# A change to a kernel

A Trainium2 kernel in raw Bass. Each change is traced through the code before it is run; then its result is given, and at the end why.

## The inputs

From the reference program:

~~~python
D_MODEL = 2048
BATCH = 1
SEQ = 512
DEPTH = 1
HEAD_DIM = 128
MOBA_HEADS = 8
MOBA_WIDTH = MOBA_HEADS * HEAD_DIM
MOBA_BLOCK = 256
MOBA_TOPK = 3
MOBA_QROWS = 128
ROPE_THETA = 500000.0
ROPE_DIM = HEAD_DIM // 4
DN_HEADS = 8
DN_KEY_DIM = 128
DN_VAL_DIM = 128
DN_QK_WIDTH = DN_HEADS * DN_KEY_DIM
DN_V_WIDTH = DN_HEADS * DN_VAL_DIM
DN_CONV_WIDTH = 4
DN_CHUNK = 64
MOE_GROUPS = 4
MOE_EXPERTS_PER_GROUP = 8
MOE_EXPERTS = MOE_GROUPS * MOE_EXPERTS_PER_GROUP
MOE_TOPK = 2
MOE_FF = 512
MOE_ROWS = 128
NORM_EPS = 1e-6
N_MOD = 6
IN_SPLITS = (MOBA_WIDTH, MOBA_WIDTH, MOBA_WIDTH, 2 * DN_QK_WIDTH + DN_V_WIDTH, DN_V_WIDTH,
             DN_HEADS, DN_HEADS, D_MODEL, D_MODEL)
IN_WIDTH = 3 * MOBA_WIDTH + 2 * DN_QK_WIDTH + 2 * DN_V_WIDTH + 2 * DN_HEADS + 2 * D_MODEL
kernel_name = "hybrid_moba_gdn_hmoe_block"
~~~

The reference program's inputs, by name, type and shape:

~~~text
x: float32 [1, 512, 2048]
c: float32 [1, 2048]
positions: int32 [1, 512]
w_ada: float32 [1, 2048, 12288]
b_ada: float32 [1, 12288]
norm_mix_pre: float32 [1, 2048]
norm_mix_post: float32 [1, 2048]
norm_ffn_pre: float32 [1, 2048]
norm_ffn_post: float32 [1, 2048]
w_in: float32 [1, 2048, 11280]
conv_w: float32 [1, 4, 3072]
dn_a_log: float32 [1, 8]
dn_dt_bias: float32 [1, 8]
dn_out_norm: float32 [1, 128]
w_branch_moba: float32 [1, 1024, 2048]
w_branch_delta: float32 [1, 1024, 2048]
w_out: float32 [1, 2048, 2048]
router_group_w: float32 [1, 2048, 4]
router_group_b: float32 [1, 4]
router_expert_w: float32 [1, 2048, 32]
router_expert_b: float32 [1, 32]
expert_w_gate: float32 [1, 32, 2048, 512]
expert_w_up: float32 [1, 32, 2048, 512]
expert_w_down: float32 [1, 32, 512, 2048]
~~~

## The kernel

This version passes the check below. Parts that the changes do not touch are left out, as marked.

~~~python
from contextlib import ExitStack, contextmanager
import numpy as np
import concourse.bass as bass
from concourse import mybir
F32 = mybir.dt.float32
F32R = mybir.dt.float32r
I32 = mybir.dt.int32
ALU = mybir.AluOpType
ACT = mybir.ActivationFunctionType
AX = mybir.AxisListType.X
P = 128
SEQ = 512
D = 2048
ND = D // P
NT = SEQ // P
HD = 128
HEADS = 8
WIDTH = HEADS * HD
# ... lines 19 to 21 left out
CHUNK = 64
CONV = 4
GROUPS, PER_GROUP = 4, 8
EXPERTS = GROUPS * PER_GROUP
# ... lines 26 to 29 left out
COLS = 512
# ... lines 31 to 43 left out
(C_ID, C_ONES, C_CUM, C_TAIL, C_DEC, C_CAUSAL, C_RANK, C_ROT, C_LEV) = (0, 1, 2, 3, 4, 5, 6, 7, 8)
N_CONST = C_LEV + len(LEVELS)
def shape_constants():
# ... lines 47 to 61 left out
    planes = np.ascontiguousarray(c.transpose(1, 0, 2))
# ... lines 63 to 68 left out
    return planes, small
class Chain:
    def __init__(self, eng, sem):
        self.eng, self.sem, self.base, self.off = eng, sem, 0, 0
    def do(self, ins):
# ... lines 74 to 81 stand in the diff
    @contextmanager
    def loop(self, n, per):
        base, off = self.base, self.off
        with self.eng.Fori(0, n) as i:
            self.base, self.off = i * per + (base + off), 0
            yield i
            assert self.off == per, f"this loop signals {self.off} times a turn"
        self.base, self.off = base, off + n * per
class Carve:
    def __init__(self, *areas):
        self.areas = [[x, 0] for x in areas]
    def take(self, shape):
        n = int(np.prod(shape[1:]))
        for area in self.areas:
            x, at = area
            if at + n <= x.shape[1]:
                area[1] += n
                part = x[:, at:at + n]
                if len(shape) == 3:
# ... lines 101 to 106 stand in the diff
        starts = {}
        def sb(name, shape, dt=F32):
            starts[name] = -(-nc.sbuf_base // 32) * 32
            return ctx.enter_context(nc.sbuf_tensor(name, shape, dt))
# ... lines 111 to 114 left out
        proj_t = dram("proj_t", [18, NT, P, SEQ])
        proj_n = dram("proj_n", [NT, P, 4 * COLS])
        mod_rows = dram("mod_rows", [16, COLS])
        T_QA, T_KA, T_DN, T_GA, T_GB = 0, 2, 4, 10, 14
        planes = sb("planes", [P, N_CONST, P])
        small = sb("small", [P, 64])
        half_pi = sb("half_pi", [P, 1])
        eps = sb("eps", [P, 1])
# ... lines 123 to 125 left out
        conv_col = sb("conv_col", [P, CONV * 3 * HEADS])
# ... lines 127 to 135 left out
        area = sb("area", [P, 2 * ND, SEQ])
        area_r = rounded("area", [P, 2 * ND, SEQ])
        u_hi, u_lo = area_r[:, 0:ND, :], area_r[:, ND:2 * ND, :]
        area_1, area_2 = area[:, 0:ND, :], area[:, ND:2 * ND, :]
        stage = sb("stage", [P, 4, COLS])
        acc = sb("acc", [P, 2, COLS])
        x_all = sb("x_all", [P, NT, D])
# ... lines 143 to 158 left out
        ps = [ctx.enter_context(nc.psum_tensor(f"ps{i}", [P, 512], F32)) for i in range(8)]
        ident = planes[:, C_ID, :]
        ones = planes[:, C_ONES, :]
# ... lines 162 to 178 left out
        s_ev_a = sem("s_ev_a")
        s_ev_v = sem("s_ev_v")
# ... lines 181 to 187 left out
        s_dve = sem("s_dve")
        s_pool = sem("s_pool")
# ... lines 190 to 193 left out
        yb_t = dram("yb_t", [HEADS, P, SEQ])
        dtb_row = sb("dtb_row", [P, HEADS])
        alog_row = sb("alog_row", [P, HEADS])
        og_row = sb("og_row", [P, HD])
        dec_in = sb("dec_in", [P, 4, NT, HEADS])
        g_nat = sb("g_nat", [P, NT, HEADS])
        beta = sb("beta", [P, NT, HEADS])
        gcum = sb("gcum", [P, NT, HEADS])
# ... lines 202 to 231 stand in the diff
        s_conv = sem("s_conv")
        s_sig = sem("s_sig")
        s_silu = sem("s_silu")
        s_sq = sem("s_sq")
        s_ss = sem("s_ss")
        s_nroot = sem("s_nroot")
        s_unit = sem("s_unit")
        s_gb = sem("s_gb")
        s_gbc = sem("s_gbc")
        s_bbc = sem("s_bbc")
        s_eg = sem("s_eg")
        s_darg = sem("s_darg")
        s_dec = sem("s_dec")
        s_kb = sem("s_kb")
        s_gram = sem("s_gram")
        s_knat = sem("s_knat")
        s_vnat = sem("s_vnat")
        s_nt = sem("s_nt")
        s_qkt = sem("s_qkt")
        s_first = sem("s_first")
        s_kfac = sem("s_kfac")
        s_vb = sem("s_vb")
        s_inv1 = sem("s_inv1")
        s_inv1_out = sem("s_inv1_out")
        s_clev = sem("s_clev")
        s_xm = sem("s_xm")
        s_xc = sem("s_xc")
        s_corr = sem("s_corr")
        s_inv = sem("s_inv")
        s_uw = sem("s_uw")
        s_u = sem("s_u")
        s_w = sem("s_w")
        s_ws = sem("s_ws")
        s_vn = sem("s_vn")
        s_sd = sem("s_sd")
        s_state = sem("s_state")
        s_osq = sem("s_osq")
        s_oms = sem("s_oms")
        s_oroot = sem("s_oroot")
        s_zsig = sem("s_zsig")
        s_on = sem("s_on")
        s_ot = sem("s_ot")
        s_ot_out = sem("s_ot_out")
# ... lines 275 to 281 stand in the diff
            return x[:, :, bass.ds(h, 1)].broadcast_to([P, NT, HD])
        def plane(c):
            return planes[:, c:c + 1, :].broadcast_to([P, NT, P])
        PARTS = [
            (IN_DN, T_DN, 4, False, 12), (IN_DN + 4 * COLS, T_DN + 4, 2, False, None),
# ... lines 287 to 291 left out
        SCALE = HD ** -0.5
        at = Carve(area_1.rearrange("p a b -> p (a b)"), area_2.rearrange("p a b -> p (a b)"))
# ... lines 294 to 315 left out
        N_IN = sum(p[2] for p in PARTS)
# ... lines 317 to 341 left out
        NR = GROUPS + EXPERTS
# ... lines 343 to 444 left out
        def _(sp):
# ... lines 446 to 463 left out
            for col0, row0, n, natural, ada0 in PARTS:
                with sp.Fori(0, n) as c:
# ... lines 466 to 469 left out
                    if ada0 is not None:
                        for s in range(4):
# ... lines 472 to 474 left out
                            sp.dma_start(ada_ring[s].rearrange("p (t n) -> p t n", t=4),
                                         w_ada_v[:, 4 * s:4 * s + 4, bass.ds((c + ada0) * COLS, COLS)]).then_inc(s_ada_slot[s], 16)
# ... lines 477 to 482 left out
            def merge_slot(c, s):
                sp.wait_ge(s_used, (c + N_IN) * 4 + (s + 1))
                sp.dma_start(raw[s][:, :].rearrange("p (t n) -> p t n", t=4),
                             (w_moba, w_delta)[s // 2][:, 4 * (s % 2):4 * (s % 2) + 4, bass.ds(c * COLS, COLS)]).then_inc(s_slot[s], 16)
            for s in range(4):
# ... lines 488 to 493 stand in the diff
            with sp.Fori(0, HEADS // 2) as i:
                for par in range(2):
                    sp.wait_ge(s_av, i * 2 + (par + 1))
                    for dst, first in ((at_q[par], T_QA * 4), (at_k[par], T_KA * 4)):
                        sp.dma_start(dst, tq[bass.ds(i * 2 + (par + first), 1)].rearrange("a p n -> (a p) n")).then_inc(s_at_in[par], 16)
                    sp.dma_start(at_v[par], proj_n[:, :, bass.ds((i * 2 + par) * HD, HD)].rearrange("b p n -> p b n")).then_inc(s_at_in[par], 16)
            sp.wait_ge(s_ya, 16 * HEADS)
            sp.dma_start(area_2[:, 0:HEADS, :], ya_t.rearrange("h p n -> p h n")).then_inc(s_yl, 16)
            sp.dma_start(area_2[:, HEADS:2 * HEADS, :], yb_t.rearrange("h p n -> p h n")).then_inc(s_yl, 16)
            with sp.Fori(1, 4) as c:
# ... lines 504 to 561 left out
        def _(pool):
            done = ada_done = 0
            for col0, row0, n, natural, ada0 in PARTS:
                with pool.Fori(0, n) as c:
                    for b in range(4):
                        pool.wait_ge((s_ev_a, s_ev_v)[b // 2], (c + done) * 2 + (b % 2 + 3))
                        dst = (proj_n[b, :, bass.ds((c + row0) * COLS, COLS)] if natural else
                               proj_t[bass.ds(c + row0, 1), b].rearrange("a p n -> (a p) n"))
                        pool.dma_start(dst,
                                     stage[:, b, :]).then_inc(s_stored[b], 16)
                    if ada0 is not None:
                        pool.wait_ge(s_row, c + (ada_done + 2))
                        pool.dma_start(mod_rows[bass.ds(c + (ada0 - N_ADA1), 1), :], row_out[:, 0, :]).then_inc(s_row_out, 16)
                done += n
                if ada0 is not None:
                    ada_done += n
            for b in range(4):
                pool.wait_ge(s_stored[b], 16 * done)
# ... lines 580 to 603 stand in the diff
                pool.dma_start(ya_t[bass.ds(h, 1)].rearrange("a p n -> (a p) n"), at_o).then_inc(s_ya, 16)
            tg = proj_t.rearrange("c b p n -> (c b) p n")
            with pool.Fori(0, 4) as c:
                for b in range(4):
                    pool.wait_ge(s_merged, c * 4 + (b + 3))
                    for k, first in enumerate((T_GA * 4, T_GB * 4)):
                        pool.dma_start(gate_in[:, (b % 2) * 2 + k, :],
                                       tg[bass.ds(c * 4 + (b + first), 1)].rearrange("a p n -> (a p) n")).then_inc(s_gate[b % 2], 16)
# ... lines 612 to 673 left out
        def _(pe):
# ... lines 675 to 706 left out
            for col0, row0, n, natural, ada0 in PARTS:
                with pe.Fori(0, n) as c:
                    for s in range(4):
                        pe.wait_ge(s_lo, (c + done) * 4 + (s + 1))
                        for b in range(4):
                            if s == 0:
                                pe.wait_ge((s_ev_a, s_ev_v)[b // 2], (c + done) * 2 + (b % 2 + 1))
                            for t in range(4):
# ... lines 715 to 723 left out
                                else:
                                    mm = split3(pe, ps[b][:, :], hi[s % 2][:, part], w_lo[:, part],
# ... lines 726 to 737 left out
            for t in range(NT):
                pe.matmul(ps[5][:, t * HEADS:(t + 1) * HEADS], planes[:, C_CUM, :], g_nat[:, t, :], start=True, stop=True)
                mm = pe.matmul(ps[5][:, (NT + t) * HEADS:(NT + t + 1) * HEADS], planes[:, C_TAIL, :], g_nat[:, t, :], start=True, stop=True)
            mm.then_inc(s_prep_pe, 1)
            def per_tile(bank, lhs, rhs):
                for t in range(NT):
                    c = slice(t * P, (t + 1) * P)
                    mm = pe.matmul(bank[:, c], lhs[:, c], rhs if rhs.shape[1] == P else rhs[:, c], start=True, stop=True)
                return mm
            def per_tile_t(bank, x):
                for t in range(NT):
# ... lines 749 to 839 stand in the diff
                    h = i * 2 + par
                    pe.wait_ge(s_at_in[par], i * 48 + 48)
                    pe.wait_ge(s_pt_out, h * NT)
                    pe.nop(nofuse=True)
                    pe.matmul(ps[4][0:ROPE, :], planes[0:ROPE, C_ROT, 0:ROPE], at_q[par][0:ROPE, :], start=True, stop=True).then_inc(s_rot, 1)
                    pe.matmul(ps[5][0:ROPE, :], planes[0:ROPE, C_ROT, 0:ROPE], at_k[par][0:ROPE, :], start=True, stop=True).then_inc(s_rot, 1)
                    pe.wait_ge(s_roped, h * 2 + 2)
                    pe.wait_ge(s_av_out, h)
                    for m in range(NT):
                        pe.matmul(ps[m][:, 0:(m + 1) * P], at_q[par][:, m * P:(m + 1) * P], at_k[par][:, 0:(m + 1) * P],
# ... lines 850 to 855 left out
                    for k in range(NT):
                        pe.wait_ge(s_pt_out, h * NT + (k + 1))
                        mm = pe.matmul(ps[0][:, k * P:SEQ], at_v[par][:, k, :], prob_t[:, k, k * P:SEQ],
# ... lines 859 to 966 left out
        def _(act):
# ... lines 968 to 1007 left out
            for col0, row0, n, natural, ada0 in PARTS:
                with act.Fori(0, n) as c:
# ... lines 1010 to 1015 left out
                    if ada0 is not None:
                        act.wait_ge(s_mod, c + (N_ADA1 + ada_done + 1))
                        act.wait_ge(s_row_out, (c + ada_done) * 16)
                        act.copy(row_out[:, 0, :], ps[7][0:1, :]).then_inc(s_row, 1)
# ... lines 1020 to 1023 left out
            ch.link(act.activation(dec_in[:, 1, :, :], dec_in[:, 2, :, :], ACT.Exp))
            ch.link(act.activation(alog_row[:, :], alog_row[:, :], ACT.Exp))
            act.activation(dec_in[:, 2, :, :], dec_in[:, 1, :, :], ACT.Ln, bias=planes[:, C_ONES, 0:1]).then_inc(s_prep_a, 1)
            act.activation(beta[:, :, :], ba[:, :, 0:HEADS], ACT.Sigmoid).then_inc(s_prep_a, 1)
            act.wait_ge(s_prep_pe, 3)
            sums = ps[5][:, 0:2 * NT * HEADS].rearrange("p (a t h) -> p a t h", a=2, t=NT)
# ... lines 1030 to 1066 stand in the diff
                    act.wait_ge(s_pt, h)
                    act.activation(prob[:, m, 0:(m + 1) * P], ps[m][:, 0:(m + 1) * P], ACT.Exp, scale=SCALE,
                                   bias=at_max[:, m:m + 1], accum_out=at_sum[:, m:m + 1]).then_inc(s_exp, 1)
                act.wait_ge(s_pt, h + 1)
                for k in range(NT):
                    act.copy(prob_t[:, k, k * P:SEQ], ps[4 + k][:, k * P:SEQ]).then_inc(s_pt_out, 1)
                act.wait_ge(s_av, h + 3)
                act.wait_ge(s_ya, h * 16)
                act.copy(at_o, ps[0][:, :]).then_inc(s_av_out, 1)
# ... lines 1076 to 1154 left out
        def _(dve):
# ... lines 1156 to 1236 left out
            ch.link(dve.tensor_tensor(dec_in[:, 0, :, :], ba[:, :, HEADS:2 * HEADS],
                                      dtb_row[:, :].rearrange("p (a h) -> p a h", a=1).broadcast_to([P, NT, HEADS]), ALU.add))
            ch.link(dve.tensor_scalar(dec_in[:, 1, :, :], dec_in[:, 0, :, :], -1.0, None, ALU.mult))
            dve.tensor_tensor(dec_in[:, 2, :, :], dec_in[:, 0, :, :], dec_in[:, 1, :, :], ALU.min).then_inc(s_prep_v, 1)
            dve.wait_ge(s_prep_a, 8)
            ch.link(dve.scalar_tensor_tensor(dec_in[:, 3, :, :], dec_in[:, 0, :, :], 0.0, dec_in[:, 2, :, :], ALU.max, ALU.add))
            ch.link(dve.tensor_scalar(dec_in[:, 3, :, :], dec_in[:, 3, :, :], -1.0, None, ALU.mult))
            dve.tensor_tensor(g_nat[:, :, :], dec_in[:, 3, :, :],
# ... lines 1245 to 1336 stand in the diff
                    for n, x in enumerate((at_q[par], at_k[par])):
                        dve.wait_ge(s_rot, h * 2 + (n + 1))
                        ch.link(dve.tensor_tensor(rot[0:ROPE, :], ps[4 + n][0:ROPE, :], sin_t[:, :], ALU.mult))
                        if n == 0:
# ... lines 1341 to 1544 left out
    planes, small = shape_constants()
# ... lines 1546 to 1556 left out
~~~

## The check

Each version is built for the chip and then run in the instruction-level simulator with its race detector on. The run must end, and the outputs must be finite and agree with the reference within bounds. A version can fail by a data race, a semaphore race, a deadlock, NaN or inf, wrong values, a read of memory that it has not written, or a refusal by the build. The simulator fills memory that was never written with NaN and refuses most reads of bytes that still belong to an earlier tile.

## Change 1, to the kernel above

~~~diff
--- before.py
+++ after.py
@@ -74,8 +74,8 @@
         ins.then_inc(self.sem, 1)
         self.off += 1
         return ins
-    def sync(self):
-        self.eng.wait_ge(self.sem, self.base + self.off)
+    def sync(self, but=0):
+        self.eng.wait_ge(self.sem, self.base + (self.off - but))
     def link(self, ins):
         self.do(ins)
         self.sync()
@@ -101,6 +101,34 @@
                     part = part.rearrange("p (a b) -> p a b", a=shape[1])
                 return part
         raise ValueError("the areas are full")
+def count(i, k, n, par):
+    return i * (2 * k) + (2 * n + par + 1)
+class DeltaHead:
+    def __init__(self, mem, banks, xin, z_in):
+        self.tb, self.sb, self.xb = banks
+        self.xin = xin
+        self.z_in = z_in
+        self.cv = mem.take([P, 3, SEQ])
+        self.kb = mem.take([P, SEQ])
+        self.e_g = mem.take([P, SEQ])
+        self.q_dec = mem.take([P, SEQ])
+        self.dec = mem.take([P, SEQ])
+        self.n_t = mem.take([P, SEQ])
+        self.qk_t = mem.take([P, SEQ])
+        self.k_bg = mem.take([P, NT, HD])
+        self.k_tail = mem.take([P, NT, HD])
+        self.v_b = mem.take([P, NT, HD])
+        self.inv = mem.take([P, SEQ])
+        self.inv_t = mem.take([P, SEQ])
+        self.state = mem.take([P, HD])
+        self.v_new = mem.take([P, HD])
+        self.g_last = mem.take([P, SEQ // CHUNK])
+        self.o_ms = mem.take([P, NT])
+        self.sq = mem.take([P, 2, SEQ])
+        self.w_t, self.u_sol, self.x_sb = self.e_g, self.kb, self.dec
+        self.z_sig = self.k_bg
+        self.c_lev = [self.cv[:, 1, :], self.cv[:, 2, :]]
+        self.o_out = self.sq[:, 0, :]
 def build(nc, a, out, dram):
     ctx = ExitStack()
     with ctx:
@@ -202,30 +230,12 @@
         tail = sb("tail", [P, NT, HEADS])
         beta_g = sb("beta_g", [P, NT, HEADS])
         PAD = CONV - 1
-        dn = Carve(area_1.rearrange("p a b -> p (a b)"), area_2.rearrange("p a b -> p (a b)"))
-        xin = dn.take([P, 3, PAD + SEQ])
-        cv = dn.take([P, 3, SEQ])
-        kb = dn.take([P, SEQ])
-        e_g = dn.take([P, SEQ])
-        q_dec = dn.take([P, SEQ])
-        dec = dn.take([P, SEQ])
-        n_t = dn.take([P, SEQ])
-        qk_t = dn.take([P, SEQ])
-        k_bg = dn.take([P, NT, HD])
-        k_tail = dn.take([P, NT, HD])
-        v_b = dn.take([P, NT, HD])
-        inv = dn.take([P, SEQ])
-        inv_t = dn.take([P, SEQ])
-        z_in = dn.take([P, NT, HD])
-        state = dn.take([P, HD])
-        v_new = dn.take([P, HD])
-        g_last = dn.take([P, SEQ // CHUNK])
-        o_ms = dn.take([P, NT])
-        w_t, u_sol, x_sb = e_g, kb, dec
-        sq = dn.take([P, 2, SEQ])
-        z_sig = k_bg
-        c_lev = [cv[:, 1, :], cv[:, 2, :]]
-        o_sb = cv[:, 0, :]
+        dn = Carve(area_1.rearrange("p a b -> p (a b)"), area_2.rearrange("p a b -> p (a b)"),
+                   x_all[:, :, :].rearrange("p a b -> p (a b)"))
+        dn_xin = [dn.take([P, 3, PAD + SEQ]) for _ in range(2)]
+        dn_z = [dn.take([P, NT, HD]) for _ in range(2)]
+        dn_heads = [DeltaHead(dn, banks, dn_xin[par], dn_z[par])
+                    for par, banks in enumerate(((ps[4], ps[5], ps[6]), (ps[0], ps[1], ps[7])))]
         s_rows = sem("s_rows")
         s_dn_in = sem("s_dn_in")
         s_dn_z = sem("s_dn_z")
@@ -275,7 +285,6 @@
         s_yb = sem("s_yb")
         NL = len(LEVELS) - 1
         NC = SEQ // CHUNK
-        TB, SB_, XB = ps[4], ps[5], ps[6]
         def tiles(x):
             return x.rearrange("p (t c) -> p t c", t=NT)
         def column(x, h):
@@ -488,6 +497,16 @@
                 merge_slot(0, s)
             for b in range(4):
                 sp.wait_ge(s_stored[b], 16 * N_IN)
+            sp.wait_ge(s_pool, 1)
+            blocks = proj_t.rearrange("c b p n -> (c b) p n")[T_DN * 4:(T_DN + 6) * 4].rearrange("(j h) p n -> h p j n", j=3)
+            with sp.Fori(0, HEADS // 2) as i:
+                sp.wait_ge(s_silu, i * 6)
+                for par in range(2):
+                    sp.dma_start(dn_xin[par][:, :, PAD:PAD + SEQ],
+                                 blocks[bass.ds(i * 2 + par, 1)].rearrange("a p j n -> (a p) j n")).then_inc(s_dn_in, 16)
+                sp.wait_ge(s_on, i * 2)
+                for par in range(2):
+                    sp.dma_start(dn_z[par], proj_n[:, :, bass.ds((i * 2 + par) * HD + WIDTH, HD)].rearrange("b p n -> p b n")).then_inc(s_dn_z, 16)
             sp.wait_ge(s_ot_out, HEADS)
             sp.wait_ge(s_yb, 16 * HEADS)
             tq = proj_t.rearrange("c b p n -> (c b) p n")
@@ -580,24 +599,22 @@
             pool.dma_start(dtb_row[:, :], a["dn_dt_bias"].broadcast_to([P, HEADS])).then_inc(s_rows, 16)
             pool.dma_start(alog_row[:, :], a["dn_a_log"].broadcast_to([P, HEADS])).then_inc(s_rows, 16)
             pool.dma_start(og_row[:, :], a["dn_out_norm"].broadcast_to([P, HD])).then_inc(s_rows, 16)
-            pool.memset(xin[:, :, 0:PAD], 0.0).then_inc(s_pool, 1)
-            pool.wait_ge(s_pool, 1)
-            blocks = proj_t.rearrange("c b p n -> (c b) p n")[T_DN * 4:(T_DN + 6) * 4].rearrange("(j h) p n -> h p j n", j=3)
-            with pool.Fori(0, HEADS) as h:
-                pool.wait_ge(s_unit, h * 2)
-                pool.dma_start(xin[:, :, PAD:PAD + SEQ], blocks[bass.ds(h, 1)].rearrange("a p j n -> (a p) j n")).then_inc(s_dn_in, 16)
-                pool.wait_ge(s_on, h)
-                pool.dma_start(z_in[:, :, :], proj_n[:, :, bass.ds(h * HD + WIDTH, HD)].rearrange("b p n -> p b n")).then_inc(s_dn_z, 16)
+            for par in range(2):
+                ins = pool.memset(dn_xin[par][:, :, 0:PAD], 0.0)
+            ins.then_inc(s_pool, 1)
+            with pool.Fori(0, HEADS // 2) as i:
                 for n in range(NL):
-                    if n == 0:
-                        pool.wait_ge(s_vnat, h + 1)
-                        pool.wait_ge(s_gram, h * 2 + 2)
-                        pool.wait_ge(s_nt, h + 1)
-                    if n >= 2:
-                        pool.wait_ge(s_xm, h * NL + (n - 1))
-                    pool.tensor_tensor(tiles(c_lev[n % 2]), tiles(n_t[:, :]), plane(C_LEV + 1 + n), ALU.mult).then_inc(s_clev, 1)
-                pool.wait_ge(s_ot_out, h + 1)
-                pool.dma_start(yb_t[bass.ds(h, 1)].rearrange("a p n -> (a p) n"), o_sb).then_inc(s_yb, 16)
+                    for par, d in enumerate(dn_heads):
+                        if n == 0:
+                            pool.wait_ge(s_vnat, count(i, 1, 0, par))
+                            pool.wait_ge(s_gram, count(i, 2, 1, par))
+                            pool.wait_ge(s_nt, count(i, 1, 0, par))
+                        if n >= 2:
+                            pool.wait_ge(s_xm, count(i, NL, n - 2, par))
+                        pool.tensor_tensor(tiles(d.c_lev[n % 2]), tiles(d.n_t), plane(C_LEV + 1 + n), ALU.mult).then_inc(s_clev, 1)
+                for par, d in enumerate(dn_heads):
+                    pool.wait_ge(s_ot_out, count(i, 1, 0, par))
+                    pool.dma_start(yb_t[bass.ds(i * 2 + par, 1)].rearrange("a p n -> (a p) n"), d.o_out).then_inc(s_yb, 16)
             pool.wait_ge(s_yb, 16 * HEADS)
             with pool.Fori(0, HEADS) as h:
                 pool.wait_ge(s_av_out, h + 1)
@@ -749,91 +766,105 @@
                     c = slice(t * P, (t + 1) * P)
                     mm = pe.transpose(bank[:, c], x[:, c], ident)
                 return mm
-            def dn_norms(h):
-                for j, bank in ((1, TB), (0, SB_)):
-                    pe.wait_ge(s_sq, h * 2 + (2 - j))
-                    if j == 1:
-                        pe.wait_ge(s_state, h * NC)
-                        pe.wait_ge(s_on, h)
-                        pe.wait_ge(s_ot_out, h)
-                    pe.matmul(bank[:, :], ones, sq[:, j, :], start=True, stop=True).then_inc(s_ss, 1)
-            def dn_decay(h):
-                pe.wait_ge(s_gb, h + 1)
-                per_tile(XB, inv, planes[:, C_CUM, :]).then_inc(s_gbc, 1)
-                pe.wait_ge(s_nroot, h * 2 + 1)
-                per_tile(TB, inv_t, ident).then_inc(s_bbc, 1)
-            def dn_gram(h):
-                pe.wait_ge(s_kb, h + 1)
-                pe.wait_ge(s_nroot, h * 2 + 2)
-                per_tile(SB_, cv[:, 1, :], kb[:, :]).then_inc(s_gram, 1)
-                pe.wait_ge(s_unit, h * 2 + 2)
-                per_tile(TB, cv[:, 1, :], cv[:, 0, :]).then_inc(s_gram, 1)
-            def dn_naturals(h):
-                pe.wait_ge(s_darg, h + 1)
-                per_tile_t(XB, cv[:, 1, :]).then_inc(s_knat, 1)
-                pe.wait_ge(s_silu, h * 3 + 3)
-                pe.wait_ge(s_qkt, h + 1)
-                per_tile_t(TB, cv[:, 2, :]).then_inc(s_vnat, 1)
-                pe.wait_ge(s_first, h + 1)
-                per_tile_t(SB_, inv_t[:, :]).then_inc(s_inv1, 1)
-            def dn_level_x(h, n):
-                if n == 0:
-                    pe.wait_ge(s_inv1_out, h + 1)
-                    pe.wait_ge(s_kfac, h * 2 + 2)
-                else:
-                    pe.wait_ge(s_inv, h * (2 * NL - 1) + 2 * n)
-                pe.wait_ge(s_clev, h * NL + (n + 1))
-                per_tile(XB, c_lev[n % 2], inv[:, :]).then_inc(s_xm, 1)
-            def dn_level_corr(h, n):
-                pe.wait_ge(s_xc, h * NL + (n + 1))
-                if n == 0:
-                    pe.wait_ge(s_vb, h + 1)
-                mm = per_tile(TB, x_sb, inv_t[:, :])
-                if n < NL - 1:
-                    mm = per_tile(SB_, inv_t, x_sb[:, :])
-                mm.then_inc(s_corr, 1)
-            def dn_solve(h):
-                pe.wait_ge(s_inv, (h + 1) * (2 * NL - 1))
-                per_tile(TB, inv_t, v_b[:, :, :].rearrange("p t c -> p (t c)"))
-                per_tile(SB_, k_bg[:, :, :].rearrange("p t c -> p (t c)"), inv_t[:, :]).then_inc(s_uw, 1)
+            def dn_norms(i):
+                for n, j in enumerate((1, 0)):
+                    for par, d in enumerate(dn_heads):
+                        pe.wait_ge(s_sq, count(i, 2, n, par))
+                        if n == 0 and par == 0:
+                            pe.wait_ge(s_state, i * 2 * NC)
+                            pe.wait_ge(s_on, i * 2)
+                            pe.wait_ge(s_ot_out, i * 2)
+                        pe.matmul((d.sb, d.tb)[j][:, :], ones, d.sq[:, j, :], start=True, stop=True).then_inc(s_ss, 1)
+            def dn_decay(i):
+                for par, d in enumerate(dn_heads):
+                    pe.wait_ge(s_gb, count(i, 1, 0, par))
+                    per_tile(d.xb, d.inv, planes[:, C_CUM, :]).then_inc(s_gbc, 1)
+                for par, d in enumerate(dn_heads):
+                    pe.wait_ge(s_nroot, count(i, 2, 0, par))
+                    per_tile(d.tb, d.inv_t, ident).then_inc(s_bbc, 1)
+            def dn_gram(i):
+                for par, d in enumerate(dn_heads):
+                    pe.wait_ge(s_kb, count(i, 1, 0, par))
+                    pe.wait_ge(s_nroot, count(i, 2, 1, par))
+                    per_tile(d.sb, d.cv[:, 1, :], d.kb).then_inc(s_gram, 1)
+                for par, d in enumerate(dn_heads):
+                    pe.wait_ge(s_unit, count(i, 2, 1, par))
+                    per_tile(d.tb, d.cv[:, 1, :], d.cv[:, 0, :]).then_inc(s_gram, 1)
+            def dn_naturals(i):
+                for par, d in enumerate(dn_heads):
+                    pe.wait_ge(s_darg, count(i, 1, 0, par))
+                    per_tile_t(d.xb, d.cv[:, 1, :]).then_inc(s_knat, 1)
+                for par, d in enumerate(dn_heads):
+                    pe.wait_ge(s_silu, count(i, 3, 2, par))
+                    pe.wait_ge(s_qkt, count(i, 1, 0, par))
+                    per_tile_t(d.tb, d.cv[:, 2, :]).then_inc(s_vnat, 1)
+                for par, d in enumerate(dn_heads):
+                    pe.wait_ge(s_first, count(i, 1, 0, par))
+                    per_tile_t(d.sb, d.inv_t).then_inc(s_inv1, 1)
+            def dn_level(i, n):
+                for par, d in enumerate(dn_heads):
+                    if n == 0:
+                        pe.wait_ge(s_inv1_out, count(i, 1, 0, par))
+                        pe.wait_ge(s_kfac, count(i, 1, 0, par))
+                    else:
+                        pe.wait_ge(s_inv, count(i, NL, n - 1, par))
+                    pe.wait_ge(s_clev, count(i, NL, n, par))
+                    per_tile(d.xb, d.c_lev[n % 2], d.inv).then_inc(s_xm, 1)
+                for par, d in enumerate(dn_heads):
+                    pe.wait_ge(s_xc, count(i, NL, n, par))
+                    if n == 0:
+                        pe.wait_ge(s_vb, count(i, 1, 0, par))
+                    mm = per_tile(d.tb, d.x_sb, d.inv_t)
+                    if n < NL - 1:
+                        mm = per_tile(d.sb, d.inv_t, d.x_sb)
+                    mm.then_inc(s_corr, 1)
+            def dn_solve(i):
+                for par, d in enumerate(dn_heads):
+                    pe.wait_ge(s_inv, count(i, NL, NL - 1, par))
+                    per_tile(d.tb, d.inv_t, d.v_b.rearrange("p t c -> p (t c)"))
+                    per_tile(d.sb, d.k_bg.rearrange("p t c -> p (t c)"), d.inv_t).then_inc(s_uw, 1)
             def rows_of(c):
                 return slice((c % 2) * CHUNK, (c % 2 + 1) * CHUNK), c // 2
-            def dn_scan_w(h, c):
+            def dn_scan_w(i, c):
                 r, t = rows_of(c)
-                if c == 1:
-                    pe.wait_ge(s_w, h + 1)
-                pe.wait_ge(s_state, h * NC + c)
-                pe.nop(nofuse=True)
-                pe.matmul(XB[r, 0:HD], w_t[:, c * CHUNK:(c + 1) * CHUNK], state[:, :], start=True, stop=True).then_inc(s_ws, 1)
-            def dn_scan_o(h, c):
+                for par, d in enumerate(dn_heads):
+                    if c == 1:
+                        pe.wait_ge(s_w, count(i, 1, 0, par))
+                    pe.wait_ge(s_state, count(i, NC, c - 1, par))
+                    pe.nop(nofuse=True)
+                    pe.matmul(d.xb[r, 0:HD], d.w_t[:, c * CHUNK:(c + 1) * CHUNK], d.state, start=True, stop=True).then_inc(s_ws, 1)
+            def dn_scan_o(i, c):
                 r, t = rows_of(c)
-                vn = u_sol[r, t * HD:(t + 1) * HD] if c == 0 else v_new[r, :]
-                if c == 0:
-                    pe.wait_ge(s_u, h + 1)
-                    pe.wait_ge(s_w, h + 1)
-                else:
-                    pe.matmul(TB[r, t * HD:(t + 1) * HD], q_dec[:, c * CHUNK:(c + 1) * CHUNK], state[:, :], start=True, stop=False)
-                    pe.wait_ge(s_vn, h * (NC - 1) + c)
-                pe.nop(nofuse=True)
-                pe.matmul(TB[r, t * HD:(t + 1) * HD], qk_t[r, c * CHUNK:(c + 1) * CHUNK], vn, start=c == 0, stop=True)
-                pe.matmul(SB_[:, 0:HD], k_tail[r, t, :], vn, start=True, stop=True).then_inc(s_sd, 1)
-            def dn_out(h):
-                pe.wait_ge(s_on, h + 1)
-                per_tile_t(XB, o_sb).then_inc(s_ot, 1)
-            with pe.Fori(0, HEADS) as h:
-                dn_norms(h)
-                dn_decay(h)
-                dn_gram(h)
-                dn_naturals(h)
+                for par, d in enumerate(dn_heads):
+                    vn = d.u_sol[r, t * HD:(t + 1) * HD] if c == 0 else d.v_new[r, :]
+                    if c == 0:
+                        pe.wait_ge(s_u, count(i, 1, 0, par))
+                        pe.wait_ge(s_w, count(i, 1, 0, par))
+                    else:
+                        pe.matmul(d.tb[r, t * HD:(t + 1) * HD], d.q_dec[:, c * CHUNK:(c + 1) * CHUNK], d.state, start=True, stop=False)
+                        pe.wait_ge(s_vn, count(i, NC - 1, c - 1, par))
+                    pe.nop(nofuse=True)
+                    pe.matmul(d.tb[r, t * HD:(t + 1) * HD], d.qk_t[r, c * CHUNK:(c + 1) * CHUNK], vn, start=c == 0, stop=True)
+                    pe.matmul(d.sb[:, 0:HD], d.k_tail[r, t, :], vn, start=True, stop=True).then_inc(s_sd, 1)
+            def dn_out(i):
+                for par, d in enumerate(dn_heads):
+                    pe.wait_ge(s_on, count(i, 1, 0, par))
+                    per_tile_t(d.xb, d.o_out).then_inc(s_ot, 1)
+            pe.wait_ge(s_ev_a, 2 * N_IN + 2)
+            pe.wait_ge(s_ev_v, 2 * N_IN + 2)
+            with pe.Fori(0, HEADS // 2) as i:
+                dn_norms(i)
+                dn_decay(i)
+                dn_gram(i)
+                dn_naturals(i)
                 for n in range(NL):
-                    dn_level_x(h, n)
-                    dn_level_corr(h, n)
-                dn_solve(h)
+                    dn_level(i, n)
+                dn_solve(i)
                 for c in range(NC):
                     if c:
-                        dn_scan_w(h, c)
-                    dn_scan_o(h, c)
-                dn_out(h)
+                        dn_scan_w(i, c)
+                    dn_scan_o(i, c)
+                dn_out(i)
             pe.sem_inc(s_av, 2)
             with pe.Fori(0, HEADS // 2) as i:
                 for par in range(2):
@@ -1030,37 +1061,50 @@
             ch.do(act.copy(gcum[:, :, :], sums[:, 0]))
             ch.do(act.activation(beta_g[:, :, :], sums[:, 0], ACT.Exp))
             act.activation(tail[:, :, :], sums[:, 1], ACT.Exp).then_inc(s_prep_a, 1)
-            with act.Fori(0, HEADS) as h:
+            with act.Fori(0, HEADS // 2) as i:
                 for n, j in enumerate((1, 0, 2)):
-                    act.wait_ge(s_conv, h * 3 + (n + 1))
-                    act.activation(xin[:, j, PAD:PAD + SEQ], cv[:, j, :], ACT.Sigmoid).then_inc(s_sig, 1)
+                    for par, d in enumerate(dn_heads):
+                        act.wait_ge(s_conv, count(i, 3, n, par))
+                        act.activation(d.xin[:, j, PAD:PAD + SEQ], d.cv[:, j, :], ACT.Sigmoid).then_inc(s_sig, 1)
+                act.wait_ge(s_yb, i * 32)
                 for n, j in enumerate((1, 0)):
-                    act.wait_ge(s_silu, h * 3 + (n + 1))
-                    act.activation(sq[:, j, :], cv[:, j, :], ACT.Square).then_inc(s_sq, 1)
-                for n, (j, bank) in enumerate(((1, TB), (0, SB_))):
-                    act.wait_ge(s_ss, h * 2 + (n + 1))
-                    act.activation(sq[:, j, :], bank[:, :], ACT.Sqrt, bias=eps[:, :]).then_inc(s_nroot, 1)
-                act.wait_ge(s_gbc, h + 1)
-                act.activation(e_g[:, :], XB[:, :], ACT.Exp).then_inc(s_eg, 1)
-                act.wait_ge(s_darg, h + 1)
-                act.activation(dec[:, :], dec[:, :], ACT.Exp).then_inc(s_dec, 1)
-                act.wait_ge(s_inv1, h + 1)
-                act.copy(inv[:, :], SB_[:, :]).then_inc(s_inv1_out, 1)
+                    for par, d in enumerate(dn_heads):
+                        act.wait_ge(s_silu, count(i, 3, n, par))
+                        act.activation(d.sq[:, j, :], d.cv[:, j, :], ACT.Square).then_inc(s_sq, 1)
+                for n, j in enumerate((1, 0)):
+                    for par, d in enumerate(dn_heads):
+                        act.wait_ge(s_ss, count(i, 2, n, par))
+                        act.activation(d.sq[:, j, :], (d.sb, d.tb)[j][:, :], ACT.Sqrt, bias=eps[:, :]).then_inc(s_nroot, 1)
+                for par, d in enumerate(dn_heads):
+                    act.wait_ge(s_gbc, count(i, 1, 0, par))
+                    act.activation(d.e_g, d.xb[:, :], ACT.Exp).then_inc(s_eg, 1)
+                for par, d in enumerate(dn_heads):
+                    act.wait_ge(s_darg, count(i, 1, 0, par))
+                    act.activation(d.dec, d.dec, ACT.Exp).then_inc(s_dec, 1)
+                for par, d in enumerate(dn_heads):
+                    act.wait_ge(s_inv1, count(i, 1, 0, par))
+                    act.copy(d.inv, d.sb[:, :]).then_inc(s_inv1_out, 1)
                 for n in range(NL):
-                    act.wait_ge(s_xm, h * NL + (n + 1))
-                    if n == 0:
-                        act.wait_ge(s_qkt, h + 1)
-                    act.copy(x_sb[:, :], XB[:, :]).then_inc(s_xc, 1)
-                act.wait_ge(s_uw, h + 1)
-                act.copy(u_sol[:, :], TB[:, :]).then_inc(s_u, 1)
-                act.wait_ge(s_dn_z, (h + 1) * 16)
-                act.activation(z_sig[:, :, :], z_in[:, :, :], ACT.Sigmoid).then_inc(s_zsig, 1)
-                act.wait_ge(s_sd, (h + 1) * NC)
-                act.activation(n_t[:, :], TB[:, :], ACT.Square).then_inc(s_osq, 1)
-                act.wait_ge(s_oms, h + 1)
-                act.activation(o_ms[:, :], o_ms[:, :], ACT.Sqrt, scale=1.0 / HD, bias=eps[:, :]).then_inc(s_oroot, 1)
-                act.wait_ge(s_ot, h + 1)
-                act.copy(o_sb, XB[:, :]).then_inc(s_ot_out, 1)
+                    for par, d in enumerate(dn_heads):
+                        act.wait_ge(s_xm, count(i, NL, n, par))
+                        if n == 0:
+                            act.wait_ge(s_qkt, count(i, 1, 0, par))
+                        act.copy(d.x_sb, d.xb[:, :]).then_inc(s_xc, 1)
+                for par, d in enumerate(dn_heads):
+                    act.wait_ge(s_uw, count(i, 1, 0, par))
+                    act.copy(d.u_sol, d.tb[:, :]).then_inc(s_u, 1)
+                act.wait_ge(s_dn_z, i * 32 + 32)
+                for par, d in enumerate(dn_heads):
+                    act.activation(d.z_sig, d.z_in, ACT.Sigmoid).then_inc(s_zsig, 1)
+                for par, d in enumerate(dn_heads):
+                    act.wait_ge(s_sd, count(i, NC, NC - 1, par))
+                    act.activation(d.n_t, d.tb[:, :], ACT.Square).then_inc(s_osq, 1)
+                for par, d in enumerate(dn_heads):
+                    act.wait_ge(s_oms, count(i, 1, 0, par))
+                    act.activation(d.o_ms, d.o_ms, ACT.Sqrt, scale=1.0 / HD, bias=eps[:, :]).then_inc(s_oroot, 1)
+                for par, d in enumerate(dn_heads):
+                    act.wait_ge(s_ot, count(i, 1, 0, par))
+                    act.copy(d.o_out, d.xb[:, :]).then_inc(s_ot_out, 1)
             with act.Fori(0, HEADS) as h:
                 for m in range(NT):
                     act.wait_ge(s_nmax, h * NT + (m + 1))
@@ -1245,92 +1289,121 @@
                               alog_row[:, :].rearrange("p (a h) -> p a h", a=1).broadcast_to([P, NT, HEADS]), ALU.mult).then_inc(s_prep_v, 1)
             dve.wait_ge(s_prep_a, 9)
             ch.link(dve.tensor_tensor(beta_g[:, :, :], beta_g[:, :, :], beta[:, :, :], ALU.mult))
-            with ch.loop(HEADS, 22) as h:
-                dve.wait_ge(s_dn_in, (h + 1) * 16)
+            with ch.loop(HEADS // 2, 54) as i:
+                dve.wait_ge(s_dn_in, i * 32 + 32)
                 for j in (1, 0, 2):
                     for k in range(CONV):
-                        w = conv_col[:, bass.ds(h + (k * 3 * HEADS + j * HEADS), 1)]
-                        src = xin[:, j, k:k + SEQ]
-                        if k == 0:
-                            ch.link(dve.tensor_scalar(cv[:, j, :], src, w, None, ALU.mult))
-                        else:
-                            ins = dve.scalar_tensor_tensor(cv[:, j, :], src, w, cv[:, j, :], ALU.mult, ALU.add)
-                            if k < CONV - 1:
-                                ch.link(ins)
+                        for par, d in enumerate(dn_heads):
+                            w = conv_col[:, bass.ds(i * 2 + (k * 3 * HEADS + j * HEADS + par), 1)]
+                            src = d.xin[:, j, k:k + SEQ]
+                            if k == 0:
+                                ch.do(dve.tensor_scalar(d.cv[:, j, :], src, w, None, ALU.mult))
                             else:
-                                ins.then_inc(s_conv, 1)
+                                ch.sync(but=0 if par and k == CONV - 1 else 1)
+                                ins = dve.scalar_tensor_tensor(d.cv[:, j, :], src, w, d.cv[:, j, :], ALU.mult, ALU.add)
+                                if k < CONV - 1:
+                                    ch.do(ins)
+                                else:
+                                    ins.then_inc(s_conv, 1)
                 for n, j in enumerate((1, 0, 2)):
-                    dve.wait_ge(s_sig, h * 3 + (n + 1))
-                    dve.tensor_tensor(cv[:, j, :], cv[:, j, :], xin[:, j, PAD:PAD + SEQ], ALU.mult).then_inc(s_silu, 1)
-                ch.do(dve.tensor_copy(tiles(inv[:, :]), column(g_nat, h)))
-                dve.tensor_copy(tiles(inv_t[:, :]), column(beta, h)).then_inc(s_gb, 1)
+                    for par, d in enumerate(dn_heads):
+                        dve.wait_ge(s_sig, count(i, 3, n, par))
+                        dve.tensor_tensor(d.cv[:, j, :], d.cv[:, j, :], d.xin[:, j, PAD:PAD + SEQ], ALU.mult).then_inc(s_silu, 1)
+                for par, d in enumerate(dn_heads):
+                    ch.do(dve.tensor_copy(tiles(d.inv), column(g_nat, i * 2 + par)))
+                    dve.tensor_copy(tiles(d.inv_t), column(beta, i * 2 + par)).then_inc(s_gb, 1)
                 for n, j in enumerate((1, 0)):
-                    dve.wait_ge(s_nroot, h * 2 + (n + 1))
-                    ch.link(dve.reciprocal(sq[:, j, :], sq[:, j, :]))
-                    dve.scalar_tensor_tensor(cv[:, j, :], cv[:, j, :], 1.0 if j else HD ** -0.5, sq[:, j, :],
-                                             ALU.mult, ALU.mult).then_inc(s_unit, 1)
-                dve.wait_ge(s_bbc, h + 1)
-                dve.wait_ge(s_unit, h * 2 + 1)
-                dve.tensor_tensor(kb[:, :], cv[:, 1, :], TB[:, :], ALU.mult).then_inc(s_kb, 1)
-                dve.wait_ge(s_eg, h + 1)
-                for t in range(NT):
-                    c = slice(t * P, (t + 1) * P)
-                    ins = dve.scalar_tensor_tensor(dec[:, c], XB[:, c], gcum[:, t, bass.ds(h, 1)], planes[:, C_DEC, :],
-                                                   ALU.subtract, ALU.add)
-                    ins.then_inc(s_darg, 1) if t == NT - 1 else ch.do(ins)
-                dve.wait_ge(s_unit, h * 2 + 2)
-                ch.do(dve.tensor_tensor(q_dec[:, :], cv[:, 0, :], e_g[:, :], ALU.mult))
-                ch.do(dve.tensor_copy(g_last[:, :], e_g[:, CHUNK - 1::CHUNK]))
-                dve.wait_ge(s_dec, h + 1)
-                dve.wait_ge(s_gram, h * 2 + 1)
-                dve.tensor_tensor(n_t[:, :], SB_[:, :], dec[:, :], ALU.mult).then_inc(s_nt, 1)
-                dve.wait_ge(s_gram, h * 2 + 2)
-                dve.tensor_tensor(qk_t[:, :], TB[:, :], dec[:, :], ALU.mult).then_inc(s_qkt, 1)
-                dve.wait_ge(s_nt, h + 1)
-                dve.wait_ge(s_gbc, h + 1)
-                dve.wait_ge(s_bbc, h + 1)
-                ch.link(dve.tensor_tensor(tiles(inv_t[:, :]), tiles(n_t[:, :]), plane(C_LEV), ALU.mult))
-                dve.tensor_tensor(tiles(inv_t[:, :]), plane(C_ID), tiles(inv_t[:, :]), ALU.subtract).then_inc(s_first, 1)
-                dve.wait_ge(s_knat, h + 1)
-                dve.tensor_tensor(k_bg[:, :, :], tiles(XB[:, :]), column(beta_g, h), ALU.mult).then_inc(s_kfac, 1)
-                dve.tensor_tensor(k_tail[:, :, :], tiles(XB[:, :]), column(tail, h), ALU.mult).then_inc(s_kfac, 1)
-                dve.wait_ge(s_vnat, h + 1)
-                dve.tensor_tensor(v_b[:, :, :], tiles(TB[:, :]), column(beta, h), ALU.mult).then_inc(s_vb, 1)
+                    for par, d in enumerate(dn_heads):
+                        dve.wait_ge(s_nroot, count(i, 2, n, par))
+                        ch.do(dve.reciprocal(d.sq[:, j, :], d.sq[:, j, :]))
+                    for par, d in enumerate(dn_heads):
+                        ch.sync(but=1 - par)
+                        dve.scalar_tensor_tensor(d.cv[:, j, :], d.cv[:, j, :], 1.0 if j else HD ** -0.5, d.sq[:, j, :],
+                                                 ALU.mult, ALU.mult).then_inc(s_unit, 1)
+                for par, d in enumerate(dn_heads):
+                    dve.wait_ge(s_bbc, count(i, 1, 0, par))
+                    dve.wait_ge(s_unit, count(i, 2, 0, par))
+                    dve.tensor_tensor(d.kb, d.cv[:, 1, :], d.tb[:, :], ALU.mult).then_inc(s_kb, 1)
+                for par, d in enumerate(dn_heads):
+                    dve.wait_ge(s_eg, count(i, 1, 0, par))
+                    for t in range(NT):
+                        c = slice(t * P, (t + 1) * P)
+                        ins = dve.scalar_tensor_tensor(d.dec[:, c], d.xb[:, c], gcum[:, t, bass.ds(i * 2 + par, 1)], planes[:, C_DEC, :],
+                                                       ALU.subtract, ALU.add)
+                        ins.then_inc(s_darg, 1) if t == NT - 1 else ch.do(ins)
+                for par, d in enumerate(dn_heads):
+                    dve.wait_ge(s_unit, count(i, 2, 1, par))
+                    ch.do(dve.tensor_tensor(d.q_dec, d.cv[:, 0, :], d.e_g, ALU.mult))
+                    ch.do(dve.tensor_copy(d.g_last, d.e_g[:, CHUNK - 1::CHUNK]))
+                for par, d in enumerate(dn_heads):
+                    dve.wait_ge(s_dec, count(i, 1, 0, par))
+                    dve.wait_ge(s_gram, count(i, 2, 0, par))
+                    dve.tensor_tensor(d.n_t, d.sb[:, :], d.dec, ALU.mult).then_inc(s_nt, 1)
+                for par, d in enumerate(dn_heads):
+                    dve.wait_ge(s_gram, count(i, 2, 1, par))
+                    dve.tensor_tensor(d.qk_t, d.tb[:, :], d.dec, ALU.mult).then_inc(s_qkt, 1)
+                for par, d in enumerate(dn_heads):
+                    dve.wait_ge(s_nt, count(i, 1, 0, par))
+                    dve.wait_ge(s_gbc, count(i, 1, 0, par))
+                    dve.wait_ge(s_bbc, count(i, 1, 0, par))
+                    ch.do(dve.tensor_tensor(tiles(d.inv_t), tiles(d.n_t), plane(C_LEV), ALU.mult))
+                for par, d in enumerate(dn_heads):
+                    ch.sync(but=1 - par)
+                    dve.tensor_tensor(tiles(d.inv_t), plane(C_ID), tiles(d.inv_t), ALU.subtract).then_inc(s_first, 1)
+                for par, d in enumerate(dn_heads):
+                    dve.wait_ge(s_knat, count(i, 1, 0, par))
+                    ch.do(dve.tensor_tensor(d.k_bg, tiles(d.xb[:, :]), column(beta_g, i * 2 + par), ALU.mult))
+                    dve.tensor_tensor(d.k_tail, tiles(d.xb[:, :]), column(tail, i * 2 + par), ALU.mult).then_inc(s_kfac, 1)
+                for par, d in enumerate(dn_heads):
+                    dve.wait_ge(s_vnat, count(i, 1, 0, par))
+                    dve.tensor_tensor(d.v_b, tiles(d.tb[:, :]), column(beta, i * 2 + par), ALU.mult).then_inc(s_vb, 1)
                 for n in range(NL):
-                    dve.wait_ge(s_corr, h * NL + (n + 1))
-                    if n < NL - 1:
-                        dve.tensor_tensor(inv_t[:, :], inv_t[:, :], TB[:, :], ALU.subtract).then_inc(s_inv, 1)
-                        dve.tensor_tensor(inv[:, :], inv[:, :], SB_[:, :], ALU.subtract).then_inc(s_inv, 1)
-                        dve.wait_ge(s_inv, h * (2 * NL - 1) + (2 * n + 2))
-                    else:
-                        dve.tensor_tensor(inv_t[:, :], inv_t[:, :], TB[:, :], ALU.subtract).then_inc(s_inv, 1)
-                dve.wait_ge(s_uw, h + 1)
-                dve.tensor_copy(w_t[:, :], SB_[:, :]).then_inc(s_w, 1)
+                    for par, d in enumerate(dn_heads):
+                        dve.wait_ge(s_corr, count(i, NL, n, par))
+                        dve.wait_ge(s_inv if n else s_first, count(i, NL if n else 1, n - 1 if n else 0, par))
+                        ins = dve.tensor_tensor(d.inv_t, d.inv_t, d.tb[:, :], ALU.subtract)
+                        if n < NL - 1:
+                            ch.do(ins)
+                            ins = dve.tensor_tensor(d.inv, d.inv, d.sb[:, :], ALU.subtract)
+                        ins.then_inc(s_inv, 1)
+                for par, d in enumerate(dn_heads):
+                    dve.wait_ge(s_uw, count(i, 1, 0, par))
+                    dve.tensor_copy(d.w_t, d.sb[:, :]).then_inc(s_w, 1)
                 for c in range(NC):
                     r, t = slice((c % 2) * CHUNK, (c % 2 + 1) * CHUNK), c // 2
                     if c:
-                        dve.wait_ge(s_ws, h * (NC - 1) + c)
-                        if c == 1:
-                            dve.wait_ge(s_u, h + 1)
-                        dve.tensor_tensor(v_new[r, :], u_sol[r, t * HD:(t + 1) * HD], XB[r, 0:HD], ALU.subtract).then_inc(s_vn, 1)
-                    dve.wait_ge(s_sd, h * NC + (c + 1))
-                    if c == 0:
-                        dve.tensor_copy(state[:, :], SB_[:, 0:HD]).then_inc(s_state, 1)
-                    else:
-                        dve.wait_ge(s_state, h * NC + c)
-                        dve.scalar_tensor_tensor(state[:, :], state[:, :], g_last[:, c:c + 1], SB_[:, 0:HD],
-                                                 ALU.mult, ALU.add).then_inc(s_state, 1)
-                dve.wait_ge(s_osq, h + 1)
-                dve.tensor_reduce(o_ms[:, :], tiles(n_t[:, :]), AX, ALU.add).then_inc(s_oms, 1)
-                dve.wait_ge(s_zsig, h + 1)
-                ch.link(dve.tensor_tensor(z_sig[:, :, :], z_sig[:, :, :], z_in[:, :, :], ALU.mult))
-                ch.link(dve.tensor_tensor(z_sig[:, :, :], z_sig[:, :, :],
-                                          og_row[:, :].rearrange("p (a c) -> p a c", a=1).broadcast_to([P, NT, HD]), ALU.mult))
-                dve.wait_ge(s_oroot, h + 1)
-                ch.link(dve.reciprocal(o_ms[:, :], o_ms[:, :]))
-                dve.wait_ge(s_yb, h * 16)
-                ch.link(dve.tensor_tensor(tiles(o_sb), tiles(TB[:, :]), o_ms[:, :].rearrange("p (t a) -> p t a", a=1).broadcast_to([P, NT, HD]), ALU.mult))
-                dve.tensor_tensor(tiles(o_sb), tiles(o_sb), z_sig[:, :, :], ALU.mult).then_inc(s_on, 1)
+                        for par, d in enumerate(dn_heads):
+                            dve.wait_ge(s_ws, count(i, NC - 1, c - 1, par))
+                            if c == 1:
+                                dve.wait_ge(s_u, count(i, 1, 0, par))
+                            dve.tensor_tensor(d.v_new[r, :], d.u_sol[r, t * HD:(t + 1) * HD], d.xb[r, 0:HD], ALU.subtract).then_inc(s_vn, 1)
+                    for par, d in enumerate(dn_heads):
+                        dve.wait_ge(s_sd, count(i, NC, c, par))
+                        if c == 0:
+                            dve.tensor_copy(d.state, d.sb[:, 0:HD]).then_inc(s_state, 1)
+                        else:
+                            dve.wait_ge(s_state, count(i, NC, c - 1, par))
+                            dve.scalar_tensor_tensor(d.state, d.state, d.g_last[:, c:c + 1], d.sb[:, 0:HD],
+                                                     ALU.mult, ALU.add).then_inc(s_state, 1)
+                for par, d in enumerate(dn_heads):
+                    dve.wait_ge(s_zsig, count(i, 1, 0, par))
+                    ch.do(dve.tensor_tensor(d.z_sig, d.z_sig, d.z_in, ALU.mult))
+                for par, d in enumerate(dn_heads):
+                    ch.sync(but=1)
+                    ch.do(dve.tensor_tensor(d.z_sig, d.z_sig,
+                                            og_row[:, :].rearrange("p (a c) -> p a c", a=1).broadcast_to([P, NT, HD]), ALU.mult))
+                for par, d in enumerate(dn_heads):
+                    dve.wait_ge(s_osq, count(i, 1, 0, par))
+                    dve.tensor_reduce(d.o_ms, tiles(d.n_t), AX, ALU.add).then_inc(s_oms, 1)
+                for par, d in enumerate(dn_heads):
+                    dve.wait_ge(s_oroot, count(i, 1, 0, par))
+                    ch.do(dve.reciprocal(d.o_ms, d.o_ms))
+                for par, d in enumerate(dn_heads):
+                    ch.sync(but=1)
+                    ch.do(dve.tensor_tensor(tiles(d.o_out), tiles(d.tb[:, :]), d.o_ms.rearrange("p (t a) -> p t a", a=1).broadcast_to([P, NT, HD]), ALU.mult))
+                for par, d in enumerate(dn_heads):
+                    ch.sync(but=1 - par)
+                    dve.tensor_tensor(tiles(d.o_out), tiles(d.o_out), d.z_sig, ALU.mult).then_inc(s_on, 1)
             with ch.loop(HEADS // 2, 2 * 16) as i:
                 for par in range(2):
                     h = i * 2 + par
~~~

### Trace

1. Hunks in order.
- `sync` gains `but`.
- `count` and `DeltaHead` are new. Each head gets its own buffers, and `o_out` is `sq[:, 0, :]` where it was `cv[:, 0, :]`.
- The carve gains `x_all`. Banks are ps4/5/6 for par 0 and ps0/1/7 for par 1.
- `TB, SB_, XB` go.
- SP takes over the `dn_xin` and `dn_z` loads (s_dn_in, s_dn_z).
- Pool gets two memsets, then c_lev and the yb stores for a pair.
- PE, ACT and DVE loops run 4 trips over pairs. The chain loop is now 54, s_kfac is raised once per head, and s_inv once per head and level.

2. Space. Each area holds 8192 words. xin takes 2·1545 = 3090, z takes 1024, so 4114. Head 0: cv ends at 5650, kb 6162, e_g 6674, q_dec 7186, dec 7698. n_t would end at 8210, so it starts area 2. There n_t, qk_t, k_bg, k_tail, v_b, inv and inv_t end at 3584, and sq at 4608. state, v_new, g_last and o_ms fit in area 1, to 7966. Head 1: cv to 6144, then kb, e_g, q_dec and dec end exactly at 8192. n_t to inv_t go to `x_all`, 3584 words. state, g_last and o_ms fit area 1, v_new goes to `x_all` at 3712, and sq ends at 4736. Everything fits, with no overlap.

3. Does the chain count agree with 54? Conv: 3·3·2 = 18. Copies 2 (20), reciprocals 4 (24), darg 6 (30), q_dec/g_last 4 (34), inv_t 2 (36), k_bg 2 (38), z_sig 4 (42), o_ms 2 (44), o_out 2 (46). The levels add 2(NL-1), so NL must be 5. CHUNK 64 has six doubling levels and `NL = len(LEVELS) - 1`, which gives 5. 46 + 8 = 54.

4. The DVE read-after-write needs a wait, as the Trainium skill's VectorE page says. Conv: k=0 signals 1 and 2. k=1 par 0 waits 1 and becomes 3; par 1 waits 2 and becomes 4. k=2 waits 3, then 4, and signals 5 and 6. k=3 par 0 waits 5, par 1 uses `but=0` and waits 6. Each wait covers its own head's previous tap. With `but=1` there, par 1 would wait only 5, so the special case is right.

5. Other `but` places. Reciprocals r0, r1: par 0 waits all but r1, par 1 waits all. inv_t is the same. z_sig: z0, z1; par 0 waits z0, signals og0; par 1 waits all but og0, hence z1. o_out: par 0 waits r0, signals o0; par 1 waits all but o0, hence r1; the last multiply waits o0, then everything. The og results precede these.

6. Index order. `count(i,k,n,par)` = 2ki+2n+par+1. s_conv, i=0: 1..6 in order n, par; conv raises n0p0, n0p1, and so on, since par is innermost at k=3. Middle trip i=2, n=1, par=1: 12+2+1+1 = 16, the fourth of that trip after 12. s_state with NC=8: c=7, par=1, i=3 gives 48+14+2 = 64, the total. s_ws and s_vn use k=7 with n=c-1 on both sides. s_kfac is now one per head and is waited as `count(i, 1, 0, par)`.

7. s_inv: the inv_t subtraction goes to the chain, and s_inv is raised by the inv subtraction. Can PE read an unfinished inv_t? VectorE is strict FIFO, and the later instruction's completion raises the semaphore. The next DVE update waits `s_inv` at level n-1, or `s_first` for n=0, so its own reads are covered too. The last level raises s_inv on inv_t itself.

8. Loads. SP waits all s_stored and `s_pool` 1 before reading proj_t. Two memsets carry one increment: each Q7 core takes instructions in order, so completion of the second covers the first. s_dn_in: two DMAs, DVE waits `i * 32 + 32`, the full sum; the next pair is issued only after `s_silu` 6i, after which xin has no reader and no sigmoid writer. s_dn_z likewise with s_on 2i, and the sigmoid and product reads of z_in precede s_on. No partial DMA count is relied on.

9. `o_out` shares sq[:, 0]. Does the next Square overwrite a row still being stored? `act.wait_ge(s_yb, i * 32)` stands before it and asks for both stores of every earlier pair. DVE writes o_out later in the same trip, behind that wait through s_sq, s_ss and s_nroot, so the removed DVE wait on s_yb is replaced. The norm matmuls' reads of sq end before s_ss.

10. Banks at entry. ps0 and ps1 were evacuated by ACT; PE waits `2 * N_IN + 2` on both eviction semaphores, matching Pool's last wait (c+done)·2+(b%2+3). ps7 was read by ACT's row copy; PE first writes it in dn_decay, after s_sq, which ACT raises later in FIFO order.

11. Banks inside a trip. tb: norms, read by Sqrt (s_nroot), bbc read for kb (s_kb, waited in the first gram loop), gram read (s_qkt), vnat read (s_vb), levels (s_inv), solve (s_u), scan; then ACT Square precedes DVE's read through osq, oms and oroot. sb: nroot n=1, nt before s_first, s_inv1_out, s_inv, s_w, s_state. xb: s_darg follows s_eg, then s_kfac, s_xc, s_vn per chunk, s_on, s_ot_out. `(d.sb, d.tb)[j]` gives tb for j=1 on both engines. Trip i+1 waits 16i, 2i, 2i in its own i.

12. Aliases. x_sb over dec: ACT waits s_qkt. w_t over e_g: DVE itself read e_g earlier, and its `ch.sync` before the second inv_t step has waited for those reads. z_sig over k_bg: both s_uw waits precede. c_lev over cv: Pool waits s_vnat and the second s_gram of its head; n≥2 waits s_xm of n-2. n_t is overwritten only after s_sd of chunk 7, past all c_lev reads.

13. Can the engines block each other? DVE finishes all conv before needing s_sig. PE's gbc pair, bbc pair and gram pair ask for values that DVE and ACT produce in the same sequence. In the scan PE writes both xb halves, then takes s_vn of par 0 and par 1 as DVE gives them. Pool stores par 0 then par 1. No cycle appears.

14. Operands: Pool touches only SBUF. DVE's two-SBUF inputs share start partitions (v_new and u_sol both use r; xb is PSUM). The attention phase starts after s_ot_out 8 and s_yb 128, so its reuse of area and banks is safe.

15. Remaining question: is `x_all` dead during this phase? Its loads and its later readers are left out. If the residual used the first load unchanged, values would be wrong. No printed line shows such a read, and the printed lines cannot close this.

16. Weighing: synchronisation, counts and space all close. The riskiest new access is head 1's buffers inside `x_all`, which no printed line closes. Among printed ones it is o_out in sq, closed by `act.wait_ge(s_yb, i * 32)`. The forecast is a pass, with wrong values through `x_all` as the main alternative.

Verdict before the run: it passes the check (chance of passing: 77 in 100).

### Result

The version passed the check.

## Why change 1 passed

A near version failed with a data race:

~~~text
RaceCondition: Single-core race (core 0)
WRITE(area) without proper synchronization with prior op READ(area) that updates s_yb to 16, but this WRITE only waited on s_yb >= 0. The prior op is SDMA packets on SWDGE queue 0 (qPoolDynamic) engines 0,1,2,3,4,5,6,7,8,9,10,11,12,13,14,15 (#107 on engine 0).
Prior Instruction I-1391 :  PL DMACopy out=[dt.float32@yb_t_dram_set:R[Pool_tmp_1389][[512, 128], [1, 512]], R64[Pool_bcreg1_lo:Pool_bcreg1_hi]] in=[dt.float32@area_set+4114:[[16384, 128], [1, 512]], R64[Pool_bcreg1_lo:Pool_bcreg1_hi]] queue=qPoolDynamic mode=Copy oob_is_err=True cce_op=AluOpType.bypass single_packet=False ant_dge_precooked=False  update:S[s_yb]+=16
[cut]
~~~

From that version to this one:

~~~diff
--- before.py
+++ after.py
@@ -129,5 +129,5 @@
         self.z_sig = self.k_bg
         self.c_lev = [self.cv[:, 1, :], self.cv[:, 2, :]]
-        self.o_out = self.cv[:, 0, :]
+        self.o_out = self.sq[:, 0, :]
 def build(nc, a, out, dram):
     ctx = ExitStack()
@@ -1067,4 +1067,5 @@
                         act.wait_ge(s_conv, count(i, 3, n, par))
                         act.activation(d.xin[:, j, PAD:PAD + SEQ], d.cv[:, j, :], ACT.Sigmoid).then_inc(s_sig, 1)
+                act.wait_ge(s_yb, i * 32)
                 for n, j in enumerate((1, 0)):
                     for par, d in enumerate(dn_heads):
@@ -1398,5 +1399,4 @@
                     dve.wait_ge(s_oroot, count(i, 1, 0, par))
                     ch.do(dve.reciprocal(d.o_ms, d.o_ms))
-                dve.wait_ge(s_yb, i * 32)
                 for par, d in enumerate(dn_heads):
                     ch.sync(but=1)
~~~

The weakest place is the row `o_out`: Pool's DMA still reads it for `yb_t` when the next pair begins. Here it is `self.sq[:, 0, :]`, and `act.wait_ge(s_yb, i * 32)` stands before the Square writes. At trip 1 it asks for 32, the full sum of both stores. DVE's later writes to `sq` follow through `s_sq`, `s_ss` and `s_nroot`.

The near version kept `o_out` in `cv[:, 0, :]`, and its only wait on `s_yb` in the DVE loop stood after the `o_ms` reciprocals. The next trip's convolution writes `cv[:, 0, :]` before reaching it, with only trip 0's wait (value 0) behind it. The message says the same: "only waited on s_yb >= 0", store source `area_set+4114`. Two `xin` buffers of 1545 words and two `z_in` of 512 make 4114, the start of head 0's `cv`. The writing instruction is cut from the message; it is likely the k=0 `tensor_scalar` for j=0.

In the original kernel the `xin` load followed the store on Pool's own queue, and DVE waited on `s_dn_in`. That likely supplied the order. This change moves the loads to SP.

The rule, from the message: a write must be ordered after the pending DMA read, here by a wait for the semaphore value that the read raises.

On a chip. No chip run of this version is shown, and a pass in the simulator leaves that open.

The trace in hindsight. The forecast was right. Step 9 decided it: it found `o_out` sharing `sq[:, 0, :]` with the next Square and closed it with `act.wait_ge(s_yb, i * 32)`. It did not note that moving the loads to SP also took away an order that the Pool queue had given.

Recounted: 54 chain signals with NL = 5, carve ends 7966 for head 0 in area 1 (head 1's `state`, `g_last` and `o_ms` take it to 8106), 8192 in area 2 and 4736 in `x_all`, `s_state` total 64, and the eviction wait `2 * N_IN + 2`.

Step 3 inferred six levels from left-out lines, and the passing run fits it. Step 15 rested on left-out users of `x_all`; the run settles that doubt for the simulator's values and races. Step 8's single increment for two memsets is likewise accepted by the run.

To carry over. When a change moves loads to another queue or moves an output row onto other scratch, find the first write to that row in the next trip, on any engine, and check that it stands behind the full count of the store that still reads the row.
